# A change to a kernel

A Trainium2 kernel in raw Bass. Each change is traced through the code before it is run; then its result is given, and at the end why.

## The inputs

From the reference program:

~~~python
D_MODEL = 1024
BATCH = 1
SEQ = 1024
DEPTH = 1
DEC_BATCH = 8
DEC_SEQ = 1
PAST_LEN = 8192
PAGE_SIZE = 128
CONV_WIDTH = 3
CONV_A_WIDTH = D_MODEL // 2
SSM_WIDTH = D_MODEL // 2
SSM_GROUP = 16
SSM_GROUPS = SSM_WIDTH // SSM_GROUP
SSM_STATE = 64
D_FF = 2816
PLE_DIM = 256
NORM_EPS = 1e-6
DT_MIN = 1e-3
DT_MAX = 1e-1
IN_PROJ_WIDTH = 3 * CONV_A_WIDTH + SSM_WIDTH + 2 * D_MODEL
SPLITS = (CONV_A_WIDTH, 2 * CONV_A_WIDTH, 3 * CONV_A_WIDTH,
          3 * CONV_A_WIDTH + SSM_WIDTH, 3 * CONV_A_WIDTH + SSM_WIDTH + D_MODEL)
kernel_name = "hybrid_shortconv_s5_convffn_step"
~~~

The reference program's inputs, by name, type and shape:

~~~text
x_prompt: float32 [1, 1024, 1024]
x_sample: float32 [8, 1, 1024]
p_prompt: float32 [1, 1, 1024, 256]
p_sample: float32 [1, 8, 1, 256]
state_conv_a: float32 [1, 8, 2, 512]
state_ssm_re: float32 [1, 8, 32, 64]
state_ssm_im: float32 [1, 8, 32, 64]
state_ffn_conv: float32 [1, 8, 2, 2816]
norm_mix: float32 [1, 1024]
w_in: float32 [1, 1024, 4096]
conv_a_w: float32 [1, 3, 512]
conv_a_b: float32 [1, 512]
w_out_a: float32 [1, 512, 1024]
log_dt: float32 [1, 32]
lam_re: float32 [1, 32, 64]
lam_im: float32 [1, 32, 64]
b_re: float32 [1, 32, 64, 16]
b_im: float32 [1, 32, 64, 16]
c_re: float32 [1, 32, 16, 64]
c_im: float32 [1, 32, 16, 64]
d_skip: float32 [1, 512]
w_glu_a: float32 [1, 512, 1024]
w_glu_b: float32 [1, 512, 1024]
w_o: float32 [1, 1024, 1024]
norm_ffn: float32 [1, 1024]
w_up: float32 [1, 1024, 5632]
ffn_conv_w: float32 [1, 3, 2816]
ffn_conv_b: float32 [1, 2816]
w_down: float32 [1, 2816, 1024]
norm_ple: float32 [1, 1024]
w_ple_gate: float32 [1, 1024, 1024]
w_ple: float32 [1, 256, 1024]
norm_final: float32 [1024]
~~~

## The kernel

This version passes the check below. Parts that the changes do not touch are left out, as marked.

~~~python
import math
from contextlib import ExitStack
import concourse.bass as bass
from concourse import mybir
F32 = mybir.dt.float32
F32R = mybir.dt.float32r
I32 = mybir.dt.int32
ALU = mybir.AluOpType
ACT = mybir.ActivationFunctionType
P = 128
D = 1024
SEQ = 1024
NB = 8
T = SEQ + NB
NCH = 3
TN = T // NCH
DT = D // P
CA = D // 2
CT = CA // P
FF = 2816
FT = FF // P
FP = FT // 2
# ... lines 23 to 28 left out
NJ = G // 2
HG = 16
NS = 64
CH = 8
# ... lines 33 to 35 left out
UW = NC + 2 * NB
# ... lines 37 to 40 left out
COEF = 2 * (CH + 1)
NPOW1 = COEF + 2
# ... lines 43 to 46 left out
NPOW = A_BLOCK(3, 1) + 1
K_MIX, K_FFN, K_PLE, K_CAW, K_CAB, K_DSK, K_FW, K_FB = 0, 8, 16, 24, 36, 40, 44, 110
NK1, NK2 = 44, 88
IN_H, IN_B, IN_C, IN_U, IN_GA, IN_GS = 0, 4, 8, 12, 16, 24
N_U, N_P2, G_P2 = 0, 4, 4
N_P3, G_P3 = 16, 16
N_P4, G_P4 = 32, 32
N_P5, G_P5 = 56, 48
N_A0, G_A0 = 64, 56
N_P6, G_P6 = 65, 57
N_END, G_END = N_P6 + 12 * (FP - 1), G_P6 + 4 * (FP - 1)
N_DOWN_END = N_END + 3
N_P7, G_P7 = N_DOWN_END + DT, G_END + 3
N_PW0, N_G1 = N_P7 + 1, N_P7 + 2
N_P7L, G_P7L = N_P7 + 4, G_P7 + 2
N_P8 = N_P7L + 12
# ... lines 63 to 71 stand in the diff
def M_YO(q):
    return M_IN(CT) + 4 * q
M_PT = M_YO(CT)
# ... lines 75 to 83 left out
class _Steps:
    def __init__(self, eng, sem):
        self.eng, self.sem, self.n, self.i, self.per = eng, sem, 0, None, 0
    def link(self, ins):
        ins.then_inc(self.sem, 1)
        self.n += 1
        self.eng.wait_ge(self.sem, self.n if self.i is None else self.i * self.per + self.n)
    def enter(self, i, per):
        self.i, self.per, self.start = i, per, self.n
    def leave(self, trips):
        assert self.n - self.start == self.per, (self.n - self.start, self.per)
        self.n = self.start + trips * self.per
        self.i = None
def decoder_step(nc, a, out):
    ctx = ExitStack()
    with ctx:
        def sem(name):
            return ctx.enter_context(nc.semaphore(name))
        base = (nc.sbuf_base + 31) // 32 * 32
        TB4 = 4 * T
        A0 = base
        B0 = A0 + 16 * TB4
# ... lines 106 to 108 left out
        def at(name, shape, off, dt=F32):
            return nc.alloc_sbuf_tensor_at(name, shape, dt, offset=off)
        XH = at("XH", [P, DT * T], A0, F32R)
        XL = at("XL", [P, DT * T], A0 + 8 * TB4, F32R)
# ... lines 113 to 117 left out
        S0N = at("S0N", [NB, 2, NJ * P], B0)
        OUTT = [at(f"OUTT{i}", [P, D], A0 + 4096 * i) for i in range(NOUT)]
        GF = at("GF", [P, D], A0 + NOUT * 4096)
        XN = at("XN", [P, DT, D], B0)
# ... lines 122 to 128 stand in the diff
        GL = at("GL", [P, 2 * T], B0 + 2 * TB4, F32R)
        PH = at("PH", [P, PT * T], B0 + 4 * TB4, F32R)
        PL = at("PL", [P, PT * T], B0 + 6 * TB4, F32R)
        SST = at("SST", [NB + 1, 2 * NJ * P], B0)
        AP = at("AP", [NJ, NPOW, P], C0)
# ... lines 134 to 148 left out
        TF = at("TF", [P, DT * T], C0)
        TH = at("TH", [P, DT * T], C0, F32R)
        DHW = at("DHW", [P, 2 * D], C0, F32R)
        DLW = at("DLW", [P, 2 * D], C0 + 8192, F32R)
# ... lines 153 to 161 left out
        UU = [at(f"U{b}", [P, CH, UW], (D0 + 18560, C0 + 16384)[b // 2] + 4 * CH * UW * (b % 2)) for b in range(4)]
        GB = at("GB", [2 * HG, NJ, P], B0)
        BBP = at("BBP", [P, 2, NJ, 2 * HG], B0 + 8192)
        APT = at("APT", [P, NPOW, NJ], D0 + 27776)
# ... lines 166 to 168 left out
        RS = at("RS", [P, T], E0)
        W0 = E0 + TB4
        WST = at("WST", [P, 2, D], W0)
        WH = at("WH", [P, 2 * D], W0 + 8192, F32R)
        WL = at("WL", [P, 2 * D], W0 + 16384, F32R)
        T0 = W0 + 24576
        TA = at("TA", [P, T], T0)
        TBf = at("TB", [P, T], T0 + TB4)
        TC = at("TC", [P, T], T0 + 2 * TB4)
        SQ = (TC, TA, TBf)
# ... lines 179 to 186 stand in the diff
        KV = at("KV", [P, NK1 + NK2], k0 + 1024)
        CB = at("CB", [P, CT + FT, 2 * NB], k0 + 1024 + 544)
        LAST = at("LAST", [P, CT + FT, NB + 2], k0 + 1568 + 1664)
        FS = at("FS", [P, 2, NJ, NB + 1], k0 + 3232 + 1056)
        S0 = at("S0", [P, 2, NJ, NB], k0 + 4288 + 1152)
# ... lines 192 to 195 left out
        EP = at("EP", [P, 1], k0 + 6464 + 128)
        TSC = at("TSC", [P, 8], T0)
        SSC = at("SSC", [P, 4], k0 + 6592 + 32)
        PS = ctx.enter_context(nc.psum_tensor("PS", [P, 8, 512], F32))
# ... lines 200 to 212 left out
        s_md = sem("s_md")
        s_mf = sem("s_mf")
# ... lines 215 to 217 left out
        s_po = sem("s_po")
        s_ev = sem("s_ev")
# ... lines 220 to 222 left out
        s_xe = [sem("s_xe0"), sem("s_xe1")]
# ... lines 224 to 228 left out
        s_xh = sem("s_xh")
        s_xl = sem("s_xl")
# ... lines 231 to 238 left out
        s_pow = sem("s_pow")
        s_w1t = sem("s_w1t")
# ... lines 241 to 244 left out
        s_us = [sem(f"s_us{q}") for q in range(CT)]
# ... lines 246 to 252 left out
        s_y0 = [sem(f"s_y0{r}") for r in range(2)]
        s_ys = [sem(f"s_ys{q}") for q in range(CT)]
# ... lines 255 to 261 stand in the diff
        s_yg = sem("s_yg")
        s_yl2 = sem("s_yl2")
# ... lines 264 to 274 left out
        s_gl = sem("s_gl")
# ... lines 276 to 279 left out
        s_p = sem("s_p")
# ... lines 281 to 290 left out
        def set3(n):
            s = n % 2
            return PS[:, 3 * s:3 * s + 3, 0:TN]
        def bank(k):
            return PS[:, 6 + k % 2, :]
# ... lines 296 to 298 left out
        def v3(t):
            return t.rearrange("p (c n) -> p c n", n=TN)
        def tile(t, m):
            return t[:, bass.ts(m, T)]
        def power_rows(eng, link, o, v, js, n, tmp, sign, between=()):
# ... lines 304 to 322 left out
        def _(sp):
# ... lines 324 to 369 left out
            def conv_group(g):
                q, part = divmod(g - G_P2, 3)
                sp.wait_ge(s_wl, g - 1)
                load(g % 2, tiles_of(win, (IN_H, IN_C, IN_B)[part] + q))
            def load_u(q, U):
                src = uscr[q * P:(q + 1) * P, :].rearrange("(g h) t -> h g t", h=HG)
                for r in range(CH):
                    i = CH - 1 - r
                    sp.dma_start(U[r * HG:(r + 1) * HG, :, NB:NB + NC], src[:, :, i * NC:(i + 1) * NC]).then_inc(s_ul[q], 16)
                sp.dma_start(U[0:HG, :, 0:NB], src[:, :, SEQ:T]).then_inc(s_ul[q], 16)
                sp.dma_start(U[P - HG:P, :, NB + NC:UW], src[:, :, SEQ:T]).then_inc(s_ul[q], 16)
            def states_turn(q):
                sp.wait_ge(s_scan, q + 1)
                sp.dma_start(sscr[q], S[:, 4 * q:4 * q + 4, :, 0:UC]).then_inc(s_sst, 16)
                sp.wait_ge(s_sst, 16 * (q + 1))
                for c in range(2):
                    for two in range(2):
                        rows = SC[q][c * NS:(c + 1) * NS, :, :].rearrange("n (j two) u -> n two j u", two=2)[:, two]
                        sp.dma_start(rows, sscr[q, two * NS:(two + 1) * NS, :, c, :]).then_inc(s_sc[q], 16)
            conv_group(G_P2)
            conv_group(G_P2 + 1)
            sp.wait_ge(s_uz, 1)
            for q in (0, 1):
# ... lines 393 to 403 stand in the diff
            sp.dma_start(w2scr, W2[:, :, :, HG:HG + P]).then_inc(s_w2s, 16)
            conv_group(G_P2 + 7)
            sp.wait_ge(s_mf, M_G + 4)
            sp.wait_ge(s_z, 1)
            for r in range(CH):
                i = CH - 1 - r
                for two in range(2):
                    rows = TO[r * HG:(r + 1) * HG, :, :].rearrange("h (j two) n -> h two j n", two=2)[:, two]
                    sp.dma_start(rows[:, :, i * HG:P], GB[two * HG:(two + 1) * HG, :, 0:P - i * HG]).then_inc(s_to, 16)
# ... lines 413 to 421 left out
            def gate_load(m, i, j):
                sp.wait_ge(s_wl, i * 4 + (G_P3 + 2 * j - 1))
                load(0, tiles_of(win, m + IN_GA))
# ... lines 425 to 436 stand in the diff
            out_load(1, 0, 1)
            def y_loads(i):
                for r in range(2):
                    sp.wait_ge(s_y0[r], 32)
                if not isinstance(i, int):
                    for q in range(1, CT):
                        sp.wait_ge(s_ys[q], 64)
                sp.wait_ge(s_yl2, i + 1)
                for g in range(8):
                    sp.dma_start(TA[g * HG:(g + 1) * HG, 0:SEQ].rearrange("h (i c) -> h i c", c=NC),
                                 yscr[i * 8 + g].rearrange("(i h) c -> h i c", h=HG)[:, :, 0:NC]).then_inc(s_yl, 16)
                    sp.dma_start(TA[g * HG:(g + 1) * HG, SEQ:T], yscr[i * 8 + g, 0:HG, NC:UC]).then_inc(s_yl, 16)
                sp.dma_start(TBf[:, :], uscr[bass.ts(i, P), :]).then_inc(s_yl, 16)
# ... lines 450 to 505 left out
            for c, part in enumerate(("re", "im")):
                half = SST[:, c * NJ * P:(c + 1) * NJ * P]
# ... lines 508 to 521 left out
        def _(pool):
# ... lines 523 to 529 left out
            def lo(g, slot, tiles=DT):
                pool.wait_ge(s_wh, g + 1)
                w = slice(slot * D, slot * D + tiles * P)
                nc.gpsimd.tensor_tensor(WL[:, w], WST[:, slot, 0:tiles * P], WH[:, w].bitcast(F32),
                                        ALU.subtract).then_inc(s_wl, 1)
            def add_squares(m, sq):
                pool.wait_ge(s_sq, m + 1)
                pool.wait_ge(s_acc, m + 1)
                nc.gpsimd.tensor_tensor(RS[:, :], RS[:, :], sq[:, :], ALU.add).then_inc(s_acc, 1)
# ... lines 539 to 543 left out
            for g in range(4):
                lo(g, g % 2)
            pool.wait_ge(s_xl1, NCH * DT)
            pool.wait_ge(s_xsp, 16)
# ... lines 548 to 556 stand in the diff
            for g in range(10, G_P3 + 1):
                lo(g, g % 2)
# ... lines 559 to 564 left out
            pool.wait_ge(s_ev, N_P4 + 3 * (DT - 1) + 1)
            nc.gpsimd.memset(RS[:, :], 0.0).then_inc(s_acc, 1)
# ... lines 567 to 596 left out
        def _(act):
            own = _Steps(act, s_ac)
            copy = lambda o, i, f=ACT.Copy, **k: nc.scalar.activation(o, i, f, **k)
# ... lines 600 to 604 left out
            def evict_misc(k, o, i, **kw):
                act.wait_ge(s_md, k + 1)
                copy(o, i, **kw).then_inc(s_mf, 1)
# ... lines 608 to 627 left out
            def split_x(c):
                for r in range(2):
                    act.wait_ge(s_xe[r], 3 * (c + 1))
                for m in range(DT):
                    copy(tile(XH, m)[:, UCOL[c]:UCOL[c + 1]], tile(XT, m)[:, UCOL[c]:UCOL[c + 1]],
                         scale=KV[:, K_MIX + m:K_MIX + m + 1]).then_inc(s_xh1, 1)
            def squares(first, end):
                for t in range(first, end):
                    act.wait_ge(s_xt, 2 * t + 2)
                    rows, ssq = (XN[:, t, :], SSQ[:, 0, t:t + 1]) if t < DT else (XS[:, :], SSQ[0:NB, 0, t:t + 1])
                    copy(rows, rows, ACT.Square, accum_out=ssq).then_inc(s_xq, 1)
            def roots(c):
                act.wait_ge(s_xq, 3 * c + 3)
                copy(SSQ[:, 1, 3 * c:3 * c + 3], SSQ[:, 0, 3 * c:3 * c + 3], ACT.Sqrt,
                     bias=EP[:, :], scale=1.0 / D).then_inc(s_xs, 1)
            def rs_evict(c):
                evict_misc(M_RS[c], RS[:, UCOL[c]:UCOL[c + 1]], bank(M_RS[c])[:, 0:UCOL[c + 1] - UCOL[c]])
            def store_u(q):
                act.wait_ge(s_ev, N_U + q + 1)
                ut = (TA, TBf)[q % 2][:, 0:SEQ].rearrange("p (i c) -> p i c", i=CH)
                act.dma_start(uscr[q * P:(q + 1) * P, 0:SEQ].rearrange("p (i c) -> p i c", i=CH), ut).then_inc(s_us[q], 16)
                act.dma_start(uscr[q * P:(q + 1) * P, SEQ:T], US[:, q, :]).then_inc(s_us[q], 16)
            act.wait_ge(s_idn, 5)
            copy(SSC[:, 2:3], EP[:, :])
            x_evict(0)
# ... lines 653 to 659 stand in the diff
            squares(0, 2)
            for t in range(3, 6):
# ... lines 662 to 667 left out
            for c in range(2):
                act.wait_ge(s_md, M_CT + c + 1)
# ... lines 670 to 673 left out
                last.then_inc(s_mf, 1)
# ... lines 675 to 677 left out
            roots(2)
            hi(2, 0, N_U + 1)
# ... lines 680 to 698 stand in the diff
            act.wait_ge(s_xsp, 16)
# ... lines 700 to 707 stand in the diff
            def evict_states(q):
                for j in range(4):
                    k = M_IN(q) + j
                    evict_misc(k, S[:, 4 * q + j, :, NB:SW], bank(k)[:, 0:2 * UC].rearrange("p (c n) -> p c n", n=UC))
            def evict_y(q):
                for s in range(4):
                    k = M_YO(q) + s
                    if q == 0:
                        yt, landed = YST[s % 2], s_y0[s % 2]
                        if s >= 2:
                            act.wait_ge(landed, 16)
                    else:
                        yt, landed = SC[q - 1][:, 2 * s:2 * s + 2], s_ys[q]
# ... lines 721 to 740 stand in the diff
                evict_misc(M_G + k, GB[:, 4 * k:4 * k + 4, :],
                           bank(M_G + k)[0:2 * HG, :].rearrange("p (j n) -> p j n", n=P))
            act.wait_ge(s_w2s, 16)
            for q in range(CT):
                evict_states(q)
            tap(1)
# ... lines 747 to 775 stand in the diff
                     ACT.Gelu_apprx_tanh).then_inc(s_yg, 1)
                copy(TC[:, SEQ:T], TA[:, SEQ:T], ACT.Gelu_apprx_tanh).then_inc(s_yg, 1)
# ... lines 778 to 780 left out
                copy(tile(YGH, i), TC[:, :]).then_inc(s_yg, 1)
# ... lines 782 to 809 left out
            def conv_tap(f):
                act.wait_ge(s_fi, f + 1)
                copy(TBf[:, :], TA[:, :], ACT.Identity, scale=KV[:, bass.ds(f + (K_FW + 2 * FT), 1)],
                     bias=KV[:, bass.ds(f + K_FB, 1)]).then_inc(s_fb, 1)
# ... lines 814 to 835 left out
            def p_hi(k):
                act.wait_ge(s_md, M_PT + k + 1)
                if k < 4:
                    kk, h = divmod(k, 2)
                    copy(PH[:, kk * T + 512 * h:kk * T + 512 * (h + 1)], bank(M_PT + k)[:, :]).then_inc(s_ph, 1)
# ... lines 841 to 851 stand in the diff
            conv_tap(FT - 1)
            gelu(FT - 1)
            p_hi(4)
            act.wait_ge(s_dst, FP * 16 + 16)
            copy(PHW[:, :], DST[:, :, :].rearrange("p f n -> p (f n)")).then_inc(s_dh, 1)
            for c in range(NCH):
                act.wait_ge(s_g, FT + c)
                copy(tile(GH, 1)[:, c * TN:(c + 1) * TN], TC[:, c * TN:(c + 1) * TN]).then_inc(s_gh, 1)
            hi(G_P7 + 1, 1, N_DOWN_END)
            for m in range(DT):
                act.wait_ge(s_ev, N_DOWN_END + m + 1)
                copy(tile(XH, m), tile(XT, m), scale=KV[:, K_PLE + m:K_PLE + m + 1]).then_inc(s_xh, 1)
# ... lines 864 to 898 left out
        def _(dve):
            own = _Steps(dve, s_dv)
# ... lines 901 to 946 left out
            half = "j (two p) -> j two p"
# ... lines 948 to 1023 left out
            nc.vector.tensor_copy(Q1[:, 0, 0:1], AP[:, r(8, 0), 0:1]).then_inc(s_pow, 1)
            def recip(count):
                dve.wait_ge(s_rt, count)
                link(nc.vector.reciprocal(RS[:, :], RS[:, :]))
            def scaled(n, o, wait_n=None):
                dve.wait_ge(s_po, (n if wait_n is None else wait_n) + 1)
                tt(v3(o), set3(n), v3(RS[:, :]), ALU.mult).then_inc(s_ev, 1)
            evict_u(2)
            dve.wait_ge(s_pow, 1)
# ... lines 1033 to 1035 left out
            cmul(r(3, 0), r(1, 0), r(2, 0), 2)
            cmul(r(5, 0), r(1, 0), r(4, 0), 4)
            evict_u(3)
# ... lines 1039 to 1045 stand in the diff
            link(tt(BB[:, 0], BN[:, 0], cf[0], ALU.mult))
            link(tt(mt, BN[:, 1], cf[1], ALU.mult))
            link(tt(BB[:, 0], BB[:, 0], mt, ALU.subtract))
# ... lines 1049 to 1061 left out
            def scan_steps(first, end):
                for i in range(first, end):
                    cmac2(blk[:, :, :, i, :], blk[:, :, :, i - 1, :], A_POW(CH, 0), NBLK)
# ... lines 1065 to 1088 left out
            def scan_spread(q):
# ... lines 1090 to 1107 left out
                nc.vector.tensor_copy(ends[:, :, :, 0:NB], S0[:, :, js, :].rearrange("p c j b -> p j c b")).then_inc(s_scan, 1)
                dve.wait_ge(s_scan, q + 1)
            def conv(o, x, t, kw, tiles, col):
# ... lines 1111 to 1113 left out
                st = CB[:, t, :] if isinstance(t, int) else CB[:, bass.ds(t, 1), :].rearrange("p t n -> p (t n)")
                st = st.rearrange("p (b k) -> p k b", k=2)
                stt(o[:, SEQ:T], st[:, 1], w(1), o[:, SEQ:T], ALU.mult, ALU.add)
# ... lines 1117 to 1147 stand in the diff
            link(nc.vector.memset(BBP[:, :, :, :], 0.0))
            for two in range(2):
                rows = slice(two * NS, two * NS + NS)
# ... lines 1151 to 1195 stand in the diff
            with dve.Fori(0, 4) as i:
                own.enter(i, 2)
                for j in range(2):
# ... lines 1199 to 1202 left out
                    dve.wait_ge(s_ev, i * 6 + (n + 2))
                    dve.wait_ge(s_po, i * 6 + (n + 3))
                    tt(v3(TBf[:, :]), set3(n + 2), v3(TBf[:, :]), ALU.mult).then_inc(s_ev, 1)
                    dve.wait_ge(s_ev, i * 6 + (n + 3))
                    dve.wait_ge(s_sg, i * 2 + (j + 1))
                    link(tt(TA[:, :], TA[:, :], TBf[:, :], ALU.mult))
                    tt(TA[:, :], TA[:, :], tile(TF, m), ALU.add).then_inc(s_tf, 1)
# ... lines 1210 to 1232 left out
            def up_b(f, j, n, wait_n):
                dve.wait_ge(s_gl, f + 1)
                scaled(n, TC[:, :], wait_n)
                dve.wait_ge(s_ev, wait_n + 1)
                dve.wait_ge(s_ge, f + 1)
                tt(TC[:, :], TC[:, :], TBf[:, :], ALU.mult).then_inc(s_g, 1)
                dve.wait_ge(s_gh, f + 1)
                tt(tile(GL, j), TC[:, :], tile(GH, j).bitcast(F32), ALU.subtract).then_inc(s_gl, 1)
# ... lines 1241 to 1261 left out
            def p_lo(k):
                dve.wait_ge(s_ph, k + 1)
                if k < 4:
                    kk, h = divmod(k, 2)
                    w = slice(kk * T + 512 * h, kk * T + 512 * (h + 1))
                    tt(PL[:, w], bank(M_PT + k)[:, :], PH[:, w].bitcast(F32), ALU.subtract).then_inc(s_mf, 1)
                else:
# ... lines 1269 to 1277 stand in the diff
            conv_a(FT - 1)
            p_lo(4)
            dve.wait_ge(s_gl, FT)
            for c in range(NCH):
# ... lines 1282 to 1285 left out
                else:
                    dve.wait_ge(s_po, n + 1)
# ... lines 1288 to 1330 left out
        def _(pe):
            mm, tr = nc.tensor.matmul, nc.tensor.transpose
            def product(n, wait_n, slot_off, ks, xh, xl, ready=None, wh=WH, wl=WL):
                if not isinstance(wait_n, int) or wait_n >= 2:
                    pe.wait_ge(s_ev, wait_n - 1)
                last = None
                for k in range(ks):
                    if ready is not None:
                        ready(k)
                    w = slice(slot_off + k * P, slot_off + (k + 1) * P)
                    for r, (ww, xx) in enumerate(((wh, xh), (wh, xl), (wl, xh))):
                        for c in range(NCH):
                            cols = slice(k * T + c * TN, k * T + (c + 1) * TN)
                            last = mm(PS[:, 3 * (n % 2) + c, 0:TN], ww[:, w], xx[:, cols],
                                      start=(k == 0 and r == 0), stop=(k == ks - 1 and r == 2))
                last.then_inc(s_po, 1)
            def group(g):
                pe.wait_ge(s_wl, g + 1)
            def misc(k):
                if k >= 2:
                    pe.wait_ge(s_mf, k - 1)
                return bank(k)
            def sum_squares(n, tiles):
                if n:
                    pe.wait_ge(s_ev, n)
                pe.wait_ge(s_acc, tiles)
                last = None
                for c in range(NCH):
                    last = mm(PS[:, 3 * ((n + 1) % 2) + c, 0:TN], ONES[:, :], RS[:, c * TN:(c + 1) * TN], start=True, stop=True)
                last.then_inc(s_nm, 1)
            def rms_read(count):
                pe.wait_ge(s_rt, count)
            def x_turn(t):
                w = P if t < DT else NB
                if t in XSTEPS:
                    pe.wait_ge(s_x[XSTEPS.index(t)], 16)
# ... lines 1367 to 1374 stand in the diff
                        last = tr(bank(half)[:, m * P:m * P + w], src, IDN[0:w, 0:w])
                    last.then_inc(s_xt, 1)
# ... lines 1377 to 1389 left out
            def u_product(q):
                n = N_U + q
                group(q)
                pe.wait_ge(s_ev, n - 1)
                for k in range(DT):
                    ws = slice((q % 2) * D + k * P, (q % 2) * D + (k + 1) * P)
                    for r, (ww, xx) in enumerate(((WH, XH), (WH, XL), (WL, XH))):
                        for c in range(NCH):
                            last = mm(PS[:, 3 * (n % 2) + c, 0:UCOL[c + 1] - UCOL[c]], ww[:, ws],
                                      xx[:, k * T + UCOL[c]:k * T + UCOL[c + 1]],
                                      start=(k == 0 and r == 0), stop=(k == DT - 1 and r == 2))
                last.then_inc(s_po, 1)
            def rs_turn(c):
                pe.wait_ge(s_rs, c + 1)
                b = misc(M_RS[c])
                for t in range(3 * c, 3 * c + 3):
                    w = P if t < DT else NB
                    last = tr(b[:, (t - 3 * c) * P:(t - 3 * c) * P + w], SSQ[0:w, 1, t:t + 1].to_broadcast([w, P]), IDN[0:w, 0:w])
                last.then_inc(s_md, 1)
            pe.wait_ge(s_idn, 5)
# ... lines 1410 to 1417 stand in the diff
            for t in range(3, 6):
                x_turn(t)
# ... lines 1420 to 1424 left out
            for r in range(2):
                pe.wait_ge(s_xe[r], DT + 1)
            for c in range(2):
# ... lines 1428 to 1430 left out
                last.then_inc(s_md, 1)
            u_chunk(1, 1, False)
            u_chunk(0, 2, True)
            rs_turn(0)
# ... lines 1435 to 1445 stand in the diff
                for j in range(NJ):
# ... lines 1447 to 1468 stand in the diff
                for j in range(4):
                    c, jj = divmod(4 * k + j, NJ)
                    last = tr(b[:, j * P:(j + 1) * P], W1T[:, c, jj, :], IDN[:, :])
                last.then_inc(s_md, 1)
            def responses():
                pe.wait_ge(s_w2, 1)
                pe.wait_ge(s_bbp, 1)
                for s in range(4):
# ... lines 1477 to 1481 left out
                    last.then_inc(s_md, 1)
# ... lines 1483 to 1492 left out
            def outputs(q):
                if q == 0:
                    pe.wait_ge(s_to, 32 * CH)
                    pe.wait_ge(s_wc, 64)
                pe.wait_ge(s_ul[q], 160 * (1 + q // 2))
                pe.wait_ge(s_sc[q], 64)
                for s in range(4):
                    b = misc(M_YO(q) + s)
                    for idx in range(2):
                        gl = 2 * s + idx
                        o = b[:, idx * UC:(idx + 1) * UC]
                        mm(o, WC[:, 8 * q + gl, :], SC[q][:, gl, :], start=True, stop=False)
                        last = mm(o, TO[:, 8 * q + gl, :], UU[q % 2][:, gl, NB:UW], start=False, stop=True)
                    last.then_inc(s_md, 1)
            def conv_product(q, part):
                g, n = G_P2 + 3 * q + part, N_P2 + 3 * q + part
                group(g)
                product(n, n, (g % 2) * D, DT, XH, XL)
# ... lines 1511 to 1513 left out
            for q in range(CT):
                inputs_to_states(q)
# ... lines 1516 to 1526 stand in the diff
                for k in range(CT):
                    pe.wait_ge(s_vl, k + 1)
                    w = slice(D + k * P, D + (k + 1) * P)
                    for r, (ww, lo) in enumerate(((WH, 0), (WH, 1), (WL, 0))):
                        x = tile(VA, VA_HI[k] + lo)
                        for c in range(NCH):
                            last = mm(PS[:, 3 * (n % 2) + c, 0:TN], ww[:, w], x[:, c * TN:(c + 1) * TN],
                                      start=(k == 0 and r == 0), stop=(k == CT - 1 and r == 2))
                last.then_inc(s_po, 1)
            def gate(n, wait_n, g):
# ... lines 1537 to 1544 stand in the diff
            gate(N_P3 + 4, N_P3 + 4, G_P3 + 4)
            with pe.Fori(1, 4) as i:
                for j in range(2):
                    n, g = N_P3 + 2 * j, G_P3 + 2 * j
                    out_a(n + 1, i * 4 + (n + 1), i * 4 + (g + 1))
                    gate(n + 2, i * 4 + (n + 2), i * 4 + (g + 2))
            def glu(n, wait_n, g):
                group(g)
                product(n + 1, wait_n + 1, D, CT, YGH, YGL, lambda k: pe.wait_ge(s_yl2, k + 2))
                product(n + 2, wait_n + 2, D + CT * P, CT, YGH, YGL)
# ... lines 1555 to 1563 left out
            with pe.Fori(0, 4) as i:
                for j in range(2):
# ... lines 1566 to 1579 stand in the diff
                pe.wait_ge(s_ev, wait_n - 1)
                last = None
# ... lines 1582 to 1589 left out
                last.then_inc(s_po, 1)
            def product_columns(n, slot_off):
                pe.wait_ge(s_ev, n - 1)
                for c in range(NCH):
                    for k in range(DT):
                        w = slice(slot_off + k * P, slot_off + (k + 1) * P)
                        for r, (ww, xx) in enumerate(((WH, XH), (WH, XL), (WL, XH))):
                            last = mm(PS[:, 3 * (n % 2) + c, 0:TN], ww[:, w], xx[:, k * T + c * TN:k * T + (c + 1) * TN],
# ... lines 1598 to 1614 stand in the diff
                    product(N_P6 + j, p * 12 + (N_P6 + j), ((G_P6 + j) % 2) * D, DT, XH, XL)
                down(N_P6 + 4, p * 12 + (N_P6 + 4), p)
            def transpose_p(k):
                b = misc(M_PT + k)
                if k < 4:
                    kk, h = divmod(k, 2)
                    for t in range(4):
                        last = tr(b[:, t * P:(t + 1) * P], PST[:, 4 * h + t, kk * P:(kk + 1) * P], IDN[:, :])
                else:
# ... lines 1624 to 1642 stand in the diff
                    for t in range(4 * k, min(4 * k + 4, CT + FT)):
                        last = tr(b[0:NB + 2, (t - 4 * k) * P:(t - 4 * k + 1) * P], LAST[:, t, :], IDN[:, :])
# ... lines 1645 to 1648 left out
                last.then_inc(s_md, 1)
# ... lines 1650 to 1699 left out
~~~

## The check

Each version is built for the chip and then run in the instruction-level simulator with its race detector on. The run must end, and the outputs must be finite and agree with the reference within bounds. A version can fail by a data race, a semaphore race, a deadlock, NaN or inf, wrong values, a read of memory that it has not written, or a refusal by the build. The simulator fills memory that was never written with NaN and refuses most reads of bytes that still belong to an earlier tile.

## Change 1, to the kernel above

~~~diff
--- before.py
+++ after.py
@@ -63,9 +63,9 @@
 M_VEC = 0
 M_CT = 1
 M_RS = (3, 4, 5)
-M_CB, M_S0 = 6, 7
-M_AP = 8
-M_W1 = M_AP + 2
+M_CB, M_S0 = 6, 8
+M_AP = (7, 9)
+M_W1 = 10
 M_G = M_W1 + 8
 def M_IN(q):
     return M_G + 4 + 4 * q
@@ -122,7 +122,6 @@
         W1T = at("W1T", [P, 2, NJ, CH * HG], B0)
         MT = at("MT", [P, NJ * (CH + 1) * HG], B0 + 16384)
         BB = at("BB", [P, 2, NJ, HG], B0 + 16384 + 9216)
-        MTP = at("MTP", [P, NJ // 2 * (CH + 1) * HG], B0 + 16384 + 9216 + 2048)
         VA = at("VA", [P, 2 * CT * T], B0, F32R)
         TL = at("TL", [P, DT * T], B0, F32R)
         GH = at("GH", [P, 2 * T], B0, F32R)
@@ -179,8 +178,8 @@
         XS = at("XS", [NB, D], T0)
         BN = at("BN", [P, 2, NJ, HG], T0 + 2 * TB4)
         CTT = at("CTT", [P, 2, NJ, HG], tiny0 + 9280)
-        ST1 = at("ST1", [P, 512], T0 + 2 * TB4)
-        ST2 = at("ST2", [P, 512], T0 + 2 * TB4 + 2048)
+        ST1 = at("ST1", [P, 512], B0 + 3 * TB4)
+        ST2 = at("ST2", [P, 512], B0 + 3 * TB4 + 2048)
         k0 = T0 + 3 * TB4
         IDN = at("IDN", [P, P], k0)
         ONES = at("ONES", [P, P], k0 + 512)
@@ -255,7 +254,6 @@
         s_yl = sem("s_yl")
         s_ci = sem("s_ci")
         s_cb = sem("s_cb")
-        s_va = sem("s_va")
         s_vh = sem("s_vh")
         s_vl = sem("s_vl")
         s_y = sem("s_y")
@@ -393,11 +391,13 @@
                 sp.wait_ge(s_us[q], 32)
                 load_u(q, UU[q])
             conv_group(G_P2 + 2)
+            conv_group(G_P2 + 3)
             sp.wait_ge(s_uz, 2)
-            for q in (2, 3):
-                sp.wait_ge(s_us[q], 32)
-                load_u(q, UU[q])
-                conv_group(G_P2 + 1 + q)
+            sp.wait_ge(s_us[2], 32)
+            load_u(2, UU[2])
+            conv_group(G_P2 + 4)
+            sp.wait_ge(s_us[3], 32)
+            load_u(3, UU[3])
             conv_group(G_P2 + 5)
             conv_group(G_P2 + 6)
             sp.wait_ge(s_w2, 1)
@@ -425,12 +425,13 @@
             def out_load(m, i, j):
                 sp.wait_ge(s_wl, i * 4 + (G_P3 + 2 * j))
                 load(1, tiles_of(woa, m), CT)
+            states_turn(0)
             gate_load(0, 0, 0)
+            states_turn(1)
             out_load(0, 0, 0)
-            for q in range(3):
-                states_turn(q)
+            states_turn(2)
+            states_turn(3)
             gate_load(1, 0, 1)
-            states_turn(3)
             for q in (2, 3):
                 sp.wait_ge(s_md, M_YO(q - 2) + 4)
                 load_u(q, UU[q - 2])
@@ -548,9 +549,10 @@
             clear_u(0)
             lo(4, 0)
             lo(5, 1)
-            pool.wait_ge(s_mf, M_AP + 2)
+            lo(6, 0)
+            pool.wait_ge(s_mf, M_AP[1] + 1)
             clear_u(1)
-            for g in range(6, 10):
+            for g in range(7, 10):
                 lo(g, g % 2)
             pool.wait_ge(s_md, M_IN(CT))
             nc.gpsimd.memset(TO[:, :, :], 0.0).then_inc(s_z, 1)
@@ -653,7 +655,7 @@
             x_evict(1)
             hi(0, 0, None)
             x_evict(2)
-            evict_misc(M_VEC, KV[:, :], bank(M_VEC)[:, 0:NK1 + NK2])
+            evict_misc(M_VEC, KV[:, :], PS[:, 5, 0:NK1 + NK2])
             act.wait_ge(s_mf, M_VEC + 1)
             split_x(0)
             hi(1, 1, None)
@@ -680,19 +682,33 @@
             for c in range(3):
                 rs_evict(c)
             hi(3, 1, N_U + 2)
-            evict_misc(M_CB, CB[:, :, :], bank(M_CB)[:, 0:(CT + FT) * 16].rearrange("p (t n) -> p t n", n=16))
-            evict_misc(M_S0, S0[:, :, :, :], bank(M_S0)[:, 0:256].rearrange("p (c j b) -> p c j b", c=2, b=NB))
             act.wait_ge(s_ang, 1)
             copy(CS[:, :, :], KF[:, :, :], ACT.Sin).then_inc(s_sin, 1)
             store_u(0)
             store_u(1)
             def powers(k):
                 r0, r1 = ((0, NPOW1), (NPOW1, NPOW))[k]
-                evict_misc(M_AP + k, APT[:, r0:r1, :], bank(M_AP + k)[:, 0:(r1 - r0) * NJ].rearrange("p (r j) -> p r j", j=NJ))
+                evict_misc(M_AP[k], APT[:, r0:r1, :], bank(M_AP[k])[:, 0:(r1 - r0) * NJ].rearrange("p (r j) -> p r j", j=NJ))
             def conv_hi(q, part):
                 g = 3 * q + part
                 hi(G_P2 + g + 2, g % 2, N_P2 + g + 1)
+            def raw_h(q):
+                act.wait_ge(s_po, N_P2 + 3 * q + 1)
+                if q:
+                    act.wait_ge(s_ev, N_P2 + 3 * q)
+                else:
+                    act.wait_ge(s_us[3], 32)
+                copy(v3(TBf[:, :]), set3(N_P2 + 3 * q)).then_inc(s_ev, 1)
+            def tap(q):
+                act.wait_ge(s_ci, q + 1)
+                if q:
+                    act.wait_ge(s_vl, q)
+                else:
+                    act.wait_ge(s_us[2], 32)
+                copy(TA[:, :], TBf[:, :], ACT.Identity, scale=KV[:, K_CAW + 2 * CT + q:K_CAW + 2 * CT + q + 1],
+                     bias=KV[:, K_CAB + q:K_CAB + q + 1]).then_inc(s_cb, 1)
             hi(4, 0, N_U + 3)
+            evict_misc(M_CB, CB[:, :, :], bank(M_CB)[:, 0:(CT + FT) * 16].rearrange("p (t n) -> p t n", n=16))
             store_u(2)
             hi(5, 1, N_P2)
             act.wait_ge(s_xl1, NCH * DT)
@@ -700,8 +716,11 @@
             powers(0)
             store_u(3)
             conv_hi(0, 0)
+            evict_misc(M_S0, S0[:, :, :, :], bank(M_S0)[:, 0:256].rearrange("p (c j b) -> p c j b", c=2, b=NB))
+            raw_h(0)
             powers(1)
             conv_hi(0, 1)
+            tap(0)
             W1f = W1[:, :, :, :].rearrange("p c j n -> p (c j) n")
             for k in range(8):
                 evict_misc(M_W1 + k, W1f[:, 4 * k:4 * k + 4, :], bank(M_W1 + k)[:, :].rearrange("p (j n) -> p j n", n=P))
@@ -721,20 +740,16 @@
                     evict_misc(k, yt[:, :, :], bank(k)[:, 0:2 * UC].rearrange("p (g c) -> p g c", c=UC))
                     act.wait_ge(s_mf, k + 1)
                     act.dma_start(yscr[8 * q + 2 * s:8 * q + 2 * s + 2].rearrange("g p c -> p g c"), yt[:, :, :]).then_inc(landed, 16)
-            def tap(q):
-                act.wait_ge(s_ci, q + 1)
-                copy(TA[:, :], TBf[:, :], ACT.Identity, scale=KV[:, K_CAW + 2 * CT + q:K_CAW + 2 * CT + q + 1],
-                     bias=KV[:, K_CAB + q:K_CAB + q + 1]).then_inc(s_cb, 1)
             def va_hi(q):
-                act.wait_ge(s_va, q + 1)
+                act.wait_ge(s_ev, N_P2 + 3 * q + 3)
                 if q == 0:
                     act.wait_ge(s_bbp, 1)
                 if q == 2:
                     act.wait_ge(s_to, 32 * CH)
                 copy(tile(VA, VA_HI[q]), TA[:, :]).then_inc(s_vh, 1)
             conv_hi(0, 2)
-            tap(0)
             conv_hi(1, 0)
+            raw_h(1)
             conv_hi(1, 1)
             va_hi(0)
             for k in range(4):
@@ -747,29 +762,32 @@
             conv_hi(1, 2)
             va_hi(1)
             conv_hi(2, 0)
+            raw_h(2)
             conv_hi(2, 1)
             tap(2)
             conv_hi(2, 2)
             va_hi(2)
             conv_hi(3, 0)
+            raw_h(3)
             conv_hi(3, 1)
-            evict_y(0)
             tap(3)
             hi(G_P3 + 1, 1, N_P3, CT)
-            evict_y(1)
             va_hi(3)
-            evict_y(2)
             def tiles_p3(i):
                 for j in range(2):
                     n, g = N_P3 + 2 * j, G_P3 + 2 * j
                     m = i * 2 + j
                     hi(g + 2, 0, i * 4 + (n + 1), DT, i, 4)
                     if isinstance(i, int) and i == 0 and j == 0:
-                        evict_y(CT - 1)
+                        evict_y(0)
+                        evict_y(1)
                     act.wait_ge(s_ev, i * 4 + (n + 1))
                     copy(tile(TF, m), tile(TF, m), ACT.Sigmoid).then_inc(s_sa, 1)
                     if j == 0 or not isinstance(i, int) or i == 0:
                         hi(g + 3, 1, i * 4 + (n + 2), CT, i, 4)
+                    if isinstance(i, int) and i == 0 and j == 0:
+                        evict_y(2)
+                        evict_y(3)
                 act.wait_ge(s_y, i + 1)
                 copy(TC[:, 0:SEQ].rearrange("p (b k i) -> p i k b", k=CH, i=CH),
                      TA[:, 0:SEQ].rearrange("p (i k b) -> p i k b", i=CH, k=CH),
@@ -841,11 +859,11 @@
                 else:
                     copy(PH[:, :].rearrange("p (k t) -> p k t", t=T)[:, :, SEQ:T],
                          bank(M_PT + k)[:, 0:2 * NB].rearrange("p (k t) -> p k t", t=NB)).then_inc(s_ph, 1)
+            p_hi(0)
+            p_hi(1)
             split_g(FT - 2, 0)
             hi(G_END + 2, 1, N_END + 1)
             hi_down(FP - 1, N_END)
-            p_hi(0)
-            p_hi(1)
             p_hi(2)
             p_hi(3)
             hi(G_P7, 0, N_END + 2)
@@ -1039,7 +1057,7 @@
             for k in range(3):
                 cmul(A_BLOCK(k + 1, 0), A_BLOCK(k, 0), A_BLOCK(k, 0), 1)
             nc.vector.tensor_copy(Q1[:, 0, 0:1], AP[:, NPOW - 1, 0:1]).then_inc(s_pow, 1)
-            dve.wait_ge(s_mf, M_AP + 1)
+            dve.wait_ge(s_mf, M_AP[0] + 1)
             dve.wait_ge(s_bn, 32)
             cf = [APT[:, COEF + c, :].unsqueeze(2).to_broadcast([P, NJ, HG]) for c in range(2)]
             mt = MT[:, 0:NJ * HG].rearrange("p (j h) -> p j h", h=HG)
@@ -1117,31 +1135,27 @@
                 link(stt(o[:, 1:SEQ], x[:, 0:SEQ - 1], w(1), o[:, 1:SEQ], ALU.mult, ALU.add))
                 stt(o[:, SEQ:T], st[:, 0], w(0), o[:, SEQ:T], ALU.mult, ALU.add)
                 return stt(o[:, 2:SEQ], x[:, 0:SEQ - 2], w(0), o[:, 2:SEQ], ALU.mult, ALU.add)
-            dve.wait_ge(s_us[2], 32)
-            dve.wait_ge(s_us[3], 32)
-            def conv_h(q):
-                if q:
-                    dve.wait_ge(s_vl, q)
-                scaled(N_P2 + 3 * q, TA[:, :])
             def conv_c(q):
-                n = N_P2 + 3 * q
-                scaled(n + 1, TBf[:, :])
-                dve.wait_ge(s_ev, n + 2)
-                tt(TBf[:, :], TBf[:, :], TA[:, :], ALU.mult).then_inc(s_ci, 1)
+                n = N_P2 + 3 * q + 1
+                dve.wait_ge(s_po, n + 1)
+                dve.wait_ge(s_ev, n)
+                tt(v3(TBf[:, :]), set3(n), v3(TBf[:, :]), ALU.mult).then_inc(s_ev, 1)
+                dve.wait_ge(s_ev, n + 1)
+                tt(TBf[:, :], TBf[:, :], TC[:, :], ALU.mult).then_inc(s_ci, 1)
                 dve.wait_ge(s_ci, q + 1)
                 nc.vector.tensor_copy(LAST[:, q, :], TBf[:, SEQ - 2:T])
             def conv_b(q):
-                n = N_P2 + 3 * q
-                scaled(n + 2, TC[:, :])
+                n = N_P2 + 3 * q + 2
                 dve.wait_ge(s_cb, q + 1)
                 link(conv(TA, TBf, q, q, CT, K_CAW))
-                dve.wait_ge(s_ev, n + 3)
-                tt(TA[:, :], TA[:, :], TC[:, :], ALU.mult).then_inc(s_va, 1)
-                dve.wait_ge(s_va, q + 1)
+                dve.wait_ge(s_po, n + 1)
+                tt(v3(TA[:, :]), set3(n), v3(TA[:, :]), ALU.mult).then_inc(s_ev, 1)
             def va_lo(q):
                 dve.wait_ge(s_vh, q + 1)
                 tt(tile(VA, VA_HI[q] + 1), TA[:, :], tile(VA, VA_HI[q]).bitcast(F32), ALU.subtract).then_inc(s_vl, 1)
-            power_rows(nc.vector, link, W1T, BB, range(NJ), CH, MT, 1, (lambda: None, lambda: conv_h(0))).then_inc(s_w1t, 1)
+            link(tt(TC[:, :], RS[:, :], RS[:, :], ALU.mult))
+            dve.wait_ge(s_md, M_S0 + 1)
+            power_rows(nc.vector, link, W1T, BB, range(NJ), CH, MT, 1, (lambda: None, lambda: None)).then_inc(s_w1t, 1)
             conv_c(0)
             power_rows(nc.vector, link, W2, CTT, range(NJ), CH + 1, MT, -1, (lambda: None, lambda: conv_b(0))).then_inc(s_w2, 1)
             dve.wait_ge(s_md, M_G)
@@ -1151,45 +1165,45 @@
                 last = nc.vector.tensor_copy(BBP[rows, :, :, two * HG:(two + 1) * HG], BB[rows, :, :, :])
             last.then_inc(s_bbp, 1)
             va_lo(0)
-            conv_h(1)
             conv_c(1)
             dve.wait_ge(s_mf, M_IN(CT))
             nc.vector.memset(S[:, :, :, 0:1], 0.0)
             scan_steps(1, 4)
             conv_b(1)
             va_lo(1)
-            scan_steps(4, 6)
-            conv_h(2)
-            scan_steps(6, CH)
+            scan_steps(4, CH)
             conv_c(2)
             scan_levels(0, 4)
             scan_samples()
-            scan_spread(0)
             conv_b(2)
             va_lo(2)
+            scan_spread(0)
             scan_spread(1)
-            conv_h(3)
+            conv_c(3)
             scan_spread(2)
-            conv_c(3)
             scan_spread(3)
             conv_b(3)
             va_lo(3)
             dve.wait_ge(s_vl, CT)
             nc.vector.tensor_copy(SSC[:, 0:1], EP[:, :]).then_inc(s_yl2, 1)
-            dve.wait_ge(s_md, M_YO(CT))
             with dve.Fori(0, 4) as i:
+                own.enter(i, 2)
                 for j in range(2):
                     n = N_P3 + 2 * j
-                    scaled(n, tile(TF, i * 2 + j), i * 4 + n)
+                    tf = tile(TF, i * 2 + j)
+                    dve.wait_ge(s_md, M_YO((2, CT)[j]))
+                    scaled(n, tf, i * 4 + n)
                     if j == 1:
                         dve.wait_ge(s_yl, i * 272 + 272)
                         tt_y = stt(TA[:, :], TBf[:, :], KV[:, bass.ds(i + K_DSK, 1)], TA[:, :], ALU.mult, ALU.add)
                         tt_y.then_inc(s_y, 1)
                     dve.wait_ge(s_sa, i * 2 + (j + 1))
+                    link(tt(tf, tf, RS[:, :], ALU.mult))
                     dve.wait_ge(s_po, i * 4 + (n + 2))
-                    tt(v3(tile(TF, i * 2 + j)), set3(n + 1), v3(tile(TF, i * 2 + j)), ALU.mult).then_inc(s_ev, 1)
+                    tt(v3(tf), set3(n + 1), v3(tf), ALU.mult).then_inc(s_ev, 1)
                 dve.wait_ge(s_yg, i * 3 + 3)
                 tt(tile(YGL, i), TC[:, :], tile(YGH, i).bitcast(F32), ALU.subtract).then_inc(s_yl2, 1)
+                own.leave(4)
             dve.wait_ge(s_yl2, CT + 1)
             nc.vector.tensor_copy(SSC[:, 0:1], EP[:, :]).then_inc(s_tf, 1)
             nc.vector.tensor_copy(SSC[:, 1:2], EP[:, :]).then_inc(s_tl, 1)
@@ -1269,9 +1283,9 @@
                     w3 = lambda t: t.rearrange("p (k t) -> p k t", t=T)[:, :, SEQ:T]
                     tt(w3(PL[:, :]), bank(M_PT + k)[:, 0:2 * NB].rearrange("p (k t) -> p k t", t=NB),
                        w3(PH[:, :].bitcast(F32)), ALU.subtract).then_inc(s_mf, 1)
-            up_b(FT - 2, 0, N_END, N_END)
             p_lo(0)
             p_lo(1)
+            up_b(FT - 2, 0, N_END, N_END)
             up_a(FT - 1, N_END + 1, N_END + 1)
             p_lo(2)
             p_lo(3)
@@ -1367,8 +1381,6 @@
                 for half in range(2):
                     if t:
                         pe.wait_ge(s_xe[half], t)
-                    if t == 3 and half == 0:
-                        pe.wait_ge(s_mf, M_VEC + 1)
                     for m in range(4):
                         f = slice((4 * half + m) * P, (4 * half + m + 1) * P)
                         src = XN[:, t, f] if t < DT else XS[:, f]
@@ -1410,8 +1422,7 @@
             for t in range(3):
                 x_turn(t)
             pe.wait_ge(s_vec, 16 * 8)
-            pe.wait_ge(s_xe[0], 3)
-            b = misc(M_VEC)
+            b = PS[:, 5, :]
             tr(b[:, 0:NK1], VA1[:, :], IDN[0:NK1, 0:NK1])
             tr(b[:, NK1:NK1 + NK2], VA2[:, :], IDN[0:NK2, 0:NK2]).then_inc(s_md, 1)
             u_chunk(0, 0, True)
@@ -1435,11 +1446,23 @@
             rs_turn(1)
             u_chunk(1, 2, False)
             rs_turn(2)
+            u_product(2)
             pe.wait_ge(s_cbn, 32)
             b = misc(M_CB)
             for t in range(CT + FT):
                 last = tr(b[:, 16 * t:16 * (t + 1)], CBN[:, t * P:(t + 1) * P], IDN[0:16, 0:16])
             last.then_inc(s_md, 1)
+            u_product(3)
+            def powers(s):
+                r0, r1 = ((0, NPOW1), (NPOW1, NPOW))[s]
+                pe.wait_ge(s_pow, s + 1)
+                b = misc(M_AP[s])
+                for r in range(r0, r1):
+                    last = tr(b[:, (r - r0) * NJ:(r - r0 + 1) * NJ], AP[:, r, :], IDN[0:NJ, 0:NJ])
+                last.then_inc(s_md, 1)
+            powers(0)
+            group(G_P2)
+            product(N_P2, N_P2, 0, DT, XH, XL)
             pe.wait_ge(s_s0n, 32)
             b = misc(M_S0)
             for c in range(2):
@@ -1447,22 +1470,11 @@
                     o = (c * NJ + j) * NB
                     last = tr(b[:, o:o + NB], S0N[:, c, j * P:(j + 1) * P], IDN[0:NB, 0:NB])
             last.then_inc(s_md, 1)
-            u_product(2)
-            u_product(3)
-            def powers(s):
-                r0, r1 = ((0, NPOW1), (NPOW1, NPOW))[s]
-                pe.wait_ge(s_pow, s + 1)
-                b = misc(M_AP + s)
-                for r in range(r0, r1):
-                    last = tr(b[:, (r - r0) * NJ:(r - r0 + 1) * NJ], AP[:, r, :], IDN[0:NJ, 0:NJ])
-                last.then_inc(s_md, 1)
-            powers(0)
-            group(G_P2)
-            product(N_P2, N_P2, 0, DT, XH, XL)
+            group(G_P2 + 1)
+            product(N_P2 + 1, N_P2 + 1, D, DT, XH, XL)
             powers(1)
-            for part in (1, 2):
-                group(G_P2 + part)
-                product(N_P2 + part, N_P2 + part, (part % 2) * D, DT, XH, XL)
+            group(G_P2 + 2)
+            product(N_P2 + 2, N_P2 + 2, 0, DT, XH, XL)
             pe.wait_ge(s_w1t, 1)
             for k in range(8):
                 b = misc(M_W1 + k)
@@ -1516,11 +1528,8 @@
             conv_product(1, 2)
             for part in range(3):
                 conv_product(2, part)
-            conv_product(3, 0)
-            conv_product(3, 1)
-            outputs(0)
-            conv_product(3, 2)
-            outputs(1)
+            for part in range(3):
+                conv_product(3, part)
             def out_a(n, wait_n, g):
                 group(g)
                 pe.wait_ge(s_ev, wait_n - 1)
@@ -1537,8 +1546,10 @@
                 group(g)
                 product(n, wait_n, 0, DT, XH, XL)
             gate(N_P3, N_P3, G_P3)
+            outputs(0)
+            outputs(1)
+            out_a(N_P3 + 1, N_P3 + 1, G_P3 + 1)
             outputs(2)
-            out_a(N_P3 + 1, N_P3 + 1, G_P3 + 1)
             outputs(3)
             gate(N_P3 + 2, N_P3 + 2, G_P3 + 2)
             out_a(N_P3 + 3, N_P3 + 3, G_P3 + 3)
@@ -1566,14 +1577,27 @@
                     group(i * 2 + (G_P5 + j))
                     product(N_P5 + j, i * 2 + (N_P5 + j), j * D, DT, TH, TL, lambda k: pe.wait_ge(s_tl, k + 2))
             group(G_A0)
-            norm_sums = lambda n, k, tiles: sum_squares(n, tiles) if k == DT - 1 else None
-            product(N_A0, N_A0, 0, DT, XH, XL, lambda k: (norm_sums(N_A0, k, DT + 1), pe.wait_ge(s_xl, k + 1)))
+            def product_lo_last(n, slot_off, count, tiles):
+                pe.wait_ge(s_ev, n - 1)
+                for lo in range(2):
+                    for k in range(DT):
+                        pe.wait_ge(s_xl if lo else s_xh, count + k + 1)
+                        if lo and k == DT // 2:
+                            sum_squares(n, tiles)
+                        w = slice(slot_off + k * P, slot_off + (k + 1) * P)
+                        for ww, xx in (((WH, XL),) if lo else ((WH, XH), (WL, XH))):
+                            for c in range(NCH):
+                                last = mm(PS[:, 3 * (n % 2) + c, 0:TN], ww[:, w], xx[:, k * T + c * TN:k * T + (c + 1) * TN],
+                                          start=(k == 0 and lo == 0 and ww is WH), stop=(k == DT - 1 and lo == 1))
+                last.then_inc(s_po, 1)
+            product_lo_last(N_A0, 0, 0, DT + 1)
             rms_read(1)
             def down(n, wait_n, p):
                 pe.wait_ge(s_dl, p + 1)
                 for m in range(DT):
-                    if isinstance(p, int) and m == 0:
-                        down_columns(n)
+                    if isinstance(p, int) and m < 2:
+                        if m == 0:
+                            down_columns(n)
                         continue
                     down_out(n + m, wait_n + m, m, GH, GL, ready=None if m else lambda k: pe.wait_ge(s_gl, p * 2 + (2 + k)))
             def down_out(n, wait_n, m, xh, xl, wh=DHW, wl=DLW, ready=None):
@@ -1598,17 +1622,20 @@
                                       start=(k == 0 and r == 0), stop=(k == DT - 1 and r == 2))
                     last.then_inc(s_pc if c < NCH - 1 else s_po, 1)
             def down_columns(n):
-                pe.wait_ge(s_ev, n - 1)
                 pe.wait_ge(s_gl, FT)
                 for k in range(2):
-                    w = slice(k * D, k * D + P)
-                    for c in range(NCH):
+                    for m in range(2):
+                        if k == 0:
+                            pe.wait_ge(s_ev, n + m - 1)
+                        w = slice(k * D + m * P, k * D + (m + 1) * P)
+                        for c in range(NCH):
+                            if k == 1 and m == 0:
+                                pe.wait_ge(s_gl, FT + 1 + c)
+                            for r, (ww, xx) in enumerate(((DHW, GH), (DHW, GL), (DLW, GH))):
+                                last = mm(PS[:, 3 * ((n + m) % 2) + c, 0:TN], ww[:, w], xx[:, k * T + c * TN:k * T + (c + 1) * TN],
+                                          start=(k == 0 and r == 0), stop=(k == 1 and r == 2))
                         if k == 1:
-                            pe.wait_ge(s_gl, FT + 1 + c)
-                        for r, (ww, xx) in enumerate(((DHW, GH), (DHW, GL), (DLW, GH))):
-                            last = mm(PS[:, 3 * (n % 2) + c, 0:TN], ww[:, w], xx[:, k * T + c * TN:k * T + (c + 1) * TN],
-                                      start=(k == 0 and r == 0), stop=(k == 1 and r == 2))
-                last.then_inc(s_po, 1)
+                            last.then_inc(s_po, 1)
             with pe.Fori(0, FP - 1) as p:
                 for j in range(4):
                     group(p * 4 + (G_P6 + j))
@@ -1624,19 +1651,20 @@
                     for kk in range(PT):
                         last = tr(b[:, kk * NB:(kk + 1) * NB], PSS[:, kk * P:(kk + 1) * P], IDN[0:NB, 0:NB])
                 last.then_inc(s_md, 1)
+            pe.wait_ge(s_p, 32)
+            transpose_p(0)
+            transpose_p(1)
             for j in range(3):
                 group(G_END + j)
                 if j < 2:
                     product(N_END + j, N_END + j, ((G_END + j) % 2) * D, DT, XH, XL)
                 else:
                     product_columns(N_END + j, ((G_END + j) % 2) * D)
-                if j == 0:
-                    pe.wait_ge(s_p, 32)
-                for k in ((0, 1), (2, 3, 4), ())[j]:
+                for k in ((2, 3), (4,), ())[j]:
                     transpose_p(k)
             down(N_DOWN_END, N_DOWN_END, FP - 1)
             group(G_P7)
-            product(N_P7, N_P7, 0, DT, XH, XL, lambda k: (norm_sums(N_P7, k, 2 * DT + 1), pe.wait_ge(s_xl, DT + k + 1)))
+            product_lo_last(N_P7, 0, DT, 2 * DT + 1)
             def states_out(k):
                 b = misc(M_OUT + k)
                 if k < 7:
~~~

### Trace

1. The hunks, in the diff's order.
- Numbers: S0 becomes misc 8, AP becomes misc 7 and 9, CB stays 6, W1 stays 10.
- `MTP` dropped. `ST1/ST2` move from TC to B0+12384. `s_va` dropped.
- SP: `load_u(2/3)`, conv groups, `states_turn`, gate/out loads reordered.
- Pool: `lo(6,0)` moves before the wait on the second AP eviction.
- ACT: M_VEC read from PSUM bank 5; CB/S0 evictions moved; new `raw_h`; `tap(0)` earlier; `evict_y` inside `tiles_p3`; `p_hi(0/1)` earlier.
- DVE: TC = RS², new `conv_c/conv_b`, scan order, gate loop with a link and split M_YO waits, `p_lo` earlier.
- PE: bank 5 for VEC, CB/S0/AP order, `outputs` after the gate, `product_lo_last`, two-tile `down_columns`, early `transpose_p`.

2. VEC in bank 5. Two waits vanish, `s_xe[0],3` and `s_mf, M_VEC+1` in `x_turn`; both guarded bank 6, which VEC no longer uses. Who next writes bank 5? `u_chunk(1,2,False)`, after `rs_turn(0)`, whose `misc(3)` waits s_mf ≥ 2. ACT evicts VEC first, so that count includes it. `KV` readers keep `act.wait_ge(s_mf, M_VEC + 1)`. Closed.

3. Misc order. PE issues 6 (CB), 7 (AP0), 8 (S0), 9 (AP1), 10. ACT evicts CB, powers(0), S0, powers(1), W1: the same order. `misc(8)` needs s_mf ≥ 7 (VEC, CT×2, RS×3, CB = 7); `misc(9)` needs 8; `misc(10)` needs 9. DVE's `M_AP[0]+1` = 8 is the count after AP0. It also covers CB, read later by `conv`. Closed.

4. S0N. It occupies B0..B0+16384, the bytes of W1T, and is now read later. DVE waits `s_md, M_S0 + 1` = 9 before `power_rows(... W1T ...)`. To reach 9, PE needs u_product(3), AP0 and product 4, and product 4 needs s_ev ≥ 3; DVE has passed `evict_u(3)` by then. No cycle. CBN's address is in lines left out; MT writes come after s_mf ≥ 8 in any case.

5. Pool and SP. `lo(6,0)` needs `hi(6)`, which is `conv_hi(0,0)`, before `powers(1)` on ACT. `clear_u(1)` writes UU[2], UU[3] over C0+16384 after s_mf ≥ 10, so AP has been read. SP's group 7 waits s_wl ≥ 6 (`lo(5)`), group 8 waits 7 (`lo(6)`). Neither needs s_uz = 2. Closed.

6. `raw_h` shares s_ev with DVE. Could increments swap? q=0: s_us[3] ≥ 32 implies `store_u(3)` passed s_ev ≥ 4; raw_h makes 5. `conv_c(0)`, n=5, waits s_po ≥ 6 and s_ev ≥ 5, and makes 6; `conv_b(0)` makes 7. q=1: raw_h waits 7, makes 8; conv_c waits 8, makes 9; conv_b 10. q=3: 13→14→15→16. Strictly ordered. PE's product n waits s_ev ≥ n−1, so a set is rewritten only after its eviction: product 6 waits 5, which is raw_h(0).

7. TBf and TA reuse. raw_h(q) overwrites TBf after `conv_b(q-1)` increments s_ev, later than both the LAST copy and the linked convolution. The Trainium skill gives VectorE a strict FIFO queue, and the link is a completion wait. `tap(q)` overwrites TA after s_vl ≥ q, so va_lo has read it. At q=0 the waits on s_us[3] and s_us[2] cover the stores from TBf and TA. `va_hi(q)` waits s_ev = 7, 10, 13, 16, the conv_b values. Closed.

8. Values. Formerly h·RS times c·RS; now h·c·TC with TC = RS², linked. Is one RS missing from b? `conv_b` multiplies TA by raw set3(n). RS is one factor per token, so it commutes with the `out_a` channel product, and the gate loop restores it: `link(tt(tf, tf, RS[:, :], ALU.mult))` before the multiply by set3(n+1). Pool clears RS only after `N_P4 + 3*(DT-1)+1`. LAST is still the fully scaled product. Each instruction has one PSUM input.

9. TC. BN shares TC, and its printed reads (BB) precede the RS² write on DVE. ST1/ST2 have left TC, so RS² survives to `conv_c(3)`. Their new bytes, 12384..16480, miss BBP (ends 12288) and GB (ends 8192), and overlap W1T and 96 bytes of MT, both finished before the scan waits s_mf ≥ M_IN(CT). This is VA tile 3 (12384..16512). `VA_HI` is in a line left out. The s_to wait at q=2 fits tiles 0/1 there, with 2/3 for q=3, whose writes follow `scan_spread(3)`.

10. ACT/DVE/PE cycles in the conv phase. `tap(0)` now precedes W1 evictions: it needs conv_c(0), which needs product 5, raw_h(0) and W1T on DVE; none needs a W1 eviction. `conv_b(0)` needs product 6, issued before PE's s_w1t wait. Middle trip: raw_h(2) needs product 10 and conv_b(1); tap(2) needs conv_c(2), product 11 and va_lo(1). Last: `conv_hi(3,1)` needs load 16, behind states_turn(0); scan_spread(0) follows va_lo(2), whose va_hi(2) is earlier on ACT. `hi(17)` needs load 17 behind states_turn(1), also before conv_c(3). No loop closes.

11. Outputs. PE: gate(16), outputs 0, 1, out_a(17), outputs 2, 3, gate(18). ACT: hi(18), evict_y 0, 1, sigmoid, hi(19), evict_y 2, 3. hi(18)'s load waits s_wl ≥ 17 after states_turn(3). hi(19)'s load is behind `s_md, M_YO(1)+4`, i.e. outputs(1), which ACT has already evicted. DVE j=0 waits M_YO(2), j=1 waits M_YO(4), evictions of which precede ACT's j=1 work. `y_loads(0)` needs only s_y0 and s_yl2 ≥ 1.

12. TF tile 0 (C0..4128) is written before outputs 2, 3 read. Does WC or TO live there? The address is left out. If the 16384-byte WC sits at C0, q takes 4096 bytes: tile 0 touches q=0 and 32 bytes of q=1, hence M_YO(2); tile 1 reaches 8256, 64 bytes into q=2, hence M_YO(CT). The waits fit that layout exactly, but it stays unproved.

13. The gate loop has two links, per = 2; waits are i·2+n, and `leave(4)` advances by 8. The assertion holds.

14. `product_lo_last`: XH guarded by s_xh count+k+1, XL by s_xl, start only on the first WH pass. The sum at lo k=4 uses the other set after s_ev ≥ n; s_acc comes from Pool, and at N_P7 from ACT too, without needing this product. Closed on printed lines.

15. `down_columns`: m=0 waits s_ev n−1, m=1 waits n, before banks of each set; s_gl FT+1+c is waited at m=0 and inherited by m=1. s_po rises once per m, in order. N_END+2's eviction does not need this product.

16. `transpose_p(0/1)` early: misc(M_PT+2) waits p_lo(0), which DVE issues before up_b; ACT has p_hi first as well. PH/PL occupy B0 tiles 4..7, disjoint from GH/GL. SP's s_p load position is left out.

17. No printed line yields a fault. The riskiest access is the early write to TF tile 0, ordered by `dve.wait_ge(s_md, M_YO((2, CT)[j]))`; next is ST1/ST2 in VA tile 3. The shared s_ev count is closed by conv_c's `dve.wait_ge(s_ev, n)` and raw_h's wait. The forecast is a pass, with the remaining doubt in unseen addresses.

Verdict before the run: it passes the check (chance of passing: 79 in 100).

### Result

The version passed the check. It also gave the right result on a Trainium2 chip.

## Why change 1 passed

A near version deadlocked:

~~~text
DeadlockException: Deadlock detected!
simulate(): machine quiescent with 21 timeline(s) still parked — deadlock:
  core 0 I-1061: parked on SemWait { wait: SyncWait { sync_type: semaphore, id: 118, ant_name: Some("s_stage1"), wait_mode: sem_ge_imm, wait_value: Some(64), wait_reg: None }, receive_overhead_ns: 4 }
  core 0 I-204: parked on SemWait { wait: SyncWait { sync_type: semaphore, id: 158, ant_name: Some("s_uz"), wait_mode: sem_ge_imm, wait_value: Some(2), wait_reg: None }, receive_overhead_ns: 0 }
[cut]
~~~

From that version to this one (the hunks that bear on the fault; 6 others are left out):

~~~diff
--- before.py
+++ after.py
@@ -392,9 +392,11 @@
                 load_u(q, UU[q])
             conv_group(G_P2 + 2)
+            conv_group(G_P2 + 3)
             sp.wait_ge(s_uz, 2)
-            for q in (2, 3):
-                sp.wait_ge(s_us[q], 32)
-                load_u(q, UU[q])
-                conv_group(G_P2 + 1 + q)
+            sp.wait_ge(s_us[2], 32)
+            load_u(2, UU[2])
+            conv_group(G_P2 + 4)
+            sp.wait_ge(s_us[3], 32)
+            load_u(3, UU[3])
             conv_group(G_P2 + 5)
             conv_group(G_P2 + 6)
@@ -717,6 +719,6 @@
             evict_misc(M_S0, S0[:, :, :, :], bank(M_S0)[:, 0:256].rearrange("p (c j b) -> p c j b", c=2, b=NB))
             raw_h(0)
+            powers(1)
             conv_hi(0, 1)
-            powers(1)
             tap(0)
             W1f = W1[:, :, :, :].rearrange("p c j n -> p (c j) n")
~~~

The place most at risk is the clearing of the second U pair, tied to the weight ring. Pool runs `clear_u(1)` only after `pool.wait_ge(s_mf, M_AP[1] + 1)`, a count of 10 that ACT's `powers(1)` supplies.

In the near version ACT issued `conv_hi(0, 1)`, which is hi(7), before `powers(1)`. SP issued `conv_group(G_P2 + 3)`, load 7, after `sp.wait_ge(s_uz, 2)`. The cycle is: hi(7) waits for load 7, load 7 sits behind s_uz, s_uz waits for Pool, and Pool waits for `powers(1)` behind hi(7).

The message names `s_uz` at 2, which is SP's wait. The other wait, `s_stage1` at 64, is likely hi(7): slot 1 holds groups 1, 3, 5 and 7, and four loads of 16 make 64. The body of `hi` is left out.

This version cuts the cycle twice. `powers(1)` stands before `conv_hi(0, 1)`, and load 7 stands before the s_uz wait, needing only s_wl ≥ 6, which `lo(5)` gives. By the printed lines either cut alone would open this cycle; neither was run alone.

The rule comes from the code: each engine meets its waits in its own program order. The message shows the waits parked.

The trace in hindsight. No single step decided it. Step 5 came nearest: it set hi(6) before `powers(1)` and load 7 before the wait, but did not ask where hi(7) stands. Step 10's cycle search left s_uz out.

Step 5 is false in "Neither needs s_uz = 2": `conv_group(G_P2 + 4)`, load 8, follows `sp.wait_ge(s_uz, 2)`; only load 7 is free of it.

Step 12 overstates in "The waits fit that layout exactly": it derives `M_YO(CT)` from tile 1 alone, and for 64 bytes in q=2 M_YO(3) would suffice for that tile, while the code waits `M_YO(CT)`, M_YO(4).

Steps 9, 12 and 16 rested on left-out lines (`VA_HI`, addresses, the s_p load). The check and chip runs showed no fault from them, without giving the addresses.

To carry over. When waits, loads or evictions are reordered across queues that share a staging ring, list for each wait everything queued behind it on that engine, and follow the chain through every engine back to its start, here SP, Pool and ACT.
